# A change to a kernel

A Trainium2 kernel in raw Bass. Each change is traced through the code before it is run; then its result is given, and at the end why.

## The inputs

From the reference program:

~~~python
D_MODEL = 2048
BATCH = 1
SEQ = 256
DEPTH = 1
ATTN_WIDTH = D_MODEL // 2
ATTN_HEAD_DIM = 128
N_ATTN_HEADS = ATTN_WIDTH // ATTN_HEAD_DIM
SSM_WIDTH = D_MODEL - ATTN_WIDTH
SSM_HEAD_DIM = 64
N_SSM_HEADS = SSM_WIDTH // SSM_HEAD_DIM
N_SSM_GROUPS = 2
SSM_HEADS_PER_GROUP = N_SSM_HEADS // N_SSM_GROUPS
D_STATE = 128
SSM_CONV = 4
SSM_CHUNK = 256
SSM_CONV_CH = SSM_WIDTH + 2 * N_SSM_GROUPS * D_STATE
MOBA_BLOCK = 256
MOBA_TOPK = 3
MOBA_Q_CHUNK = 32
REL_BUCKETS = 32
REL_MAX_DIST = 128
FFN_DIM = 5632
FFN_CONV = 3
IN_COLS = 3 * ATTN_WIDTH + 2 * SSM_WIDTH + 2 * N_SSM_GROUPS * D_STATE + N_SSM_HEADS
EPS = 1e-6
D_MIX = D_MODEL
D_RWKV = D_MIX // 2
RWKV_HEAD = 64
RWKV_HEADS = D_RWKV // RWKV_HEAD
D_POOL = D_MIX - D_RWKV
POOL_WINDOWS = (2, 4, 8, 16)
N_POOL_GROUPS = len(POOL_WINDOWS)
POOL_GROUP = D_POOL // N_POOL_GROUPS
DECAY_LORA = max(32, int(round(1.8 * D_RWKV ** 0.5 / 32)) * 32)
AAA_LORA = max(32, int(round(1.8 * D_RWKV ** 0.5 / 32)) * 32)
def setup_inputs(seed=0):
    out = dict(first_inputs(seed))
    for name, value in second_inputs(seed + 1).items():
        if name != "x":
            out[name + "_2"] = value
    return out
def setup_inputs(seed=0):
    import zlib
    import numpy as np
    out = dict(_drawn_inputs(seed))
    spreads = {}
    factors = {'b_ada': 3.378,
     'norm_mix_g': 2.854,
     'attn_norm_g': 4.889,
     'conv_ssm_b': 8.0,
     'd_skip': 21.514,
     'ssm_norm_g': 4.38,
     'norm_ffn_g': 3.214,
     'conv_ffn_b': 8.0,
     'b_ada_2': 3.534,
     'w2_2': 2.808,
     'a0_2': 5.474,
     'ln_x_w_2': 5.15,
     'ln_x_b_2': 33.223,
     'pool_b_2': 21.428,
     'conv_b_2': 8.0,
     'pool_scale_2': 3.737,
     'norm2_g_2': 3.203}
    for name, (base, spread) in spreads.items():
        noise = np.random.default_rng([zlib.crc32(name.encode()), seed]).standard_normal(out[name].shape)
        drawn = base * np.exp(spread * noise) if base else spread * noise
        out[name] = jnp.asarray(drawn.astype(out[name].dtype))
    for name, factor in factors.items():
        out[name] = (out[name] * factor).astype(out[name].dtype)
    return out
~~~

## The kernel

This version passes the check below. Parts that the changes do not touch are left out, as marked.

~~~python
from contextlib import ExitStack
import numpy as np
import concourse.bass as bass
from concourse import mybir
F32 = mybir.dt.float32
F32R = mybir.dt.float32r
ALU = mybir.AluOpType
ACT = mybir.ActivationFunctionType
AX_X = mybir.AxisListType.X
P = 128
D = 2048
T = 256
KT = D // P
# ... lines 14 to 29 left out
FFN_A, FFN_B = 12, 10
UNIT = 2048
IN1, OUT1, UP1A, UP1B, IN2, OUT2, UP2A, UP2B = 0, 12, 16, 28, 38, 47, 51, 63
U_IN1 = 0
U_OUT1 = U_IN1 + 48
U_UP1A = U_OUT1 + 16
U_DN1A = U_UP1A + 4 * FFN_A
U_UP1B = U_DN1A + 2 * FFN_A
U_DN1B = U_UP1B + 4 * FFN_B
U_IN2 = U_DN1B + 2 * FFN_B
U_OUT2 = U_IN2 + 36
U_UP2A = U_OUT2 + 16
U_DN2A = U_UP2A + 4 * FFN_A
U_UP2B = U_DN2A + 2 * FFN_A
U_DN2B = U_UP2B + 4 * FFN_B
UNITS = U_DN2B + 2 * FFN_B
SHIFT_M, SCALE_M, GATE_M, SHIFT_F, SCALE_F, GATE_F = (KT * i for i in range(6))
MODS = 6 * KT
PARAMS = [("b_ada", 2 * MODS), ("mix_g", KT), ("ffn_g", KT), ("final_g", KT), ("mix_g2", KT), ("ffn_g2", KT),
          ("final_g2", KT), ("attn_g", HT), ("ssm_g", HT), ("ssm_cw", 48), ("ssm_cb", 12), ("d_skip", HT),
          ("dt_bias", 1), ("a_log", 1), ("zero", KT), ("fcw", 4 * 88), ("fcw2", 4 * 88), ("mu", 24), ("mu_tail", 3),
# ... lines 51 to 93 left out
class Steps:
# ... lines 95 to 104 left out
    def enter(self, i, first, per):
        self.base = self.off + self.k
        self.off, self.k, self.per = i * per + (self.base - per * first), 0, per
# ... lines 108 to 110 left out
def build_program(nc, a, out, stop=99, dumps=()):
    with ExitStack() as ctx:
# ... lines 113 to 138 left out
        x = sb(ctx, "x", [P, KT, T])
        with ExitStack() as under:
            u_pool = sb(under, "u_pool", [P, HT, T])
        h_hi = sb(ctx, "h_hi", [P, KT, T], F32R)
        h_lo = sb(ctx, "h_lo", [P, KT, T], F32R)
        par = sb(ctx, "par", [P, NPAR])
        mod = sb(ctx, "mod", [P, 2 * MODS])
        gain = sb(ctx, "gain", [P, KT])
# ... lines 147 to 151 left out
        ps = ctx.enter_context(nc.psum_tensor("ps", [P, 8, 512], F32))
        with ExitStack() as s:
            hid_hi = sb(s, "hid_hi", [P, 2 * FFN_A, T], F32R)
            hid_lo = sb(s, "hid_lo", [P, 2 * FFN_A, T], F32R)
# ... lines 156 to 207 left out
        scratch = nc.dram_tensor("bias_rows", [HEADS, 384], F32, kind="Internal")
# ... lines 209 to 216 left out
        sq_ready, sq_used, var_ready, root_ready, rstd_ready = (
            sem("sq_ready"), sem("sq_used"), sem("var_ready"), sem("root_ready"), sem("rstd_ready"))
        n_t, n_hi, n_lo = sem("n_t"), sem("n_hi"), sem("n_lo")
# ... lines 220 to 222 left out
        down_evac = sem("down_evac")
# ... lines 224 to 242 left out
        N_H1, N_SSM, N_ATT, N_F1, N_H2, N_POOL, N_RWKV, N_F2 = 0, 16, 24, 32, 48, 64, 72, 80
        def ada_after(pairs, i):
            return range(pairs - 4 + i, pairs - 3 + i) if 0 <= pairs - 4 + i < pairs else ()
        def bank(b, a0=0, a1=T):
            return ps[:, b, a0:a1]
        def chunk_runs(eng, c0, c1, e0, body):
            n = (c1 - c0) // 2
            if n >= 2:
                with eng.Fori(0, n) as i:
                    body(i * 2 + c0, (e0 + c0) % 2)
                    body(i * 2 + (c0 + 1), (e0 + c0 + 1) % 2)
# ... lines 254 to 259 stand in the diff
            L = dict(x=x, h_hi=h_hi, h_lo=h_lo, mod=mod, rstd=rstd, xbc=xbc, qk=qk, v_tok=v_tok, z_ssm=z_ssm, rkv=rkv, x_tok=x_tok,
                     cb_t=cb_t, dtcs=dtcs, bias=bias)
            sp.wait_ge(S("dump"), 2)
            if stop == 5:
                sp.wait_ge(x_ready, 16)
# ... lines 265 to 271 left out
        def _(sp):
            def load_w(u, slot, first=False):
                if not first:
# ... lines 275 to 282 left out
            def chunks(u0, c0, c1, p0, pairs):
                def body(c):
                    for i in range(4):
                        load_w(u0 + 4 * c + i, i)
                        for q in ada_after(pairs, i + 1):
                            load_ada(pairs * c + (p0 - pairs * c0 + q))
                if c1 - c0 >= 2:
                    with sp.Fori(c0, c1) as c:
                        body(c)
                else:
                    for c in range(c0, c1):
                        body(c)
            sp.dma_start(ada_c[:], a["c"].partition_broadcast(P)).then_inc(c_in, 16)
            def load_first_ada(q, slot, first=False):
                if not first:
# ... lines 298 to 308 left out
            with sp.Fori(1, ADA_FIRST // 4) as b:
# ... lines 310 to 314 left out
            if stop < 2:
                sp.wait_ge(n_lo, 16)
                return dump(sp)
            chunks(U_IN1, 1, 12, 32, 3)
            chunks(U_OUT1, 0, 1, 65, 3)
# ... lines 320 to 329 left out
            if stop < 4:
                sp.wait_ge(n_lo, N_F1)
                return dump(sp)
            chunks(U_OUT1, 1, 4, 68, 3)
            if stop < 5:
                return dump(sp)
            chunks(U_UP1A, 0, 1, 77, 3)
            chunks(U_UP1A, 1, 9, 80, 2)
            sp.wait_ge(ada_done, 2 * MODS)
            sp.dma_start(ada_c[:], a["c_2"].partition_broadcast(P)).then_inc(c_in, 16)
            load_ada(MODS)
            load_ada(MODS + 1)
            chunks(U_UP1A, 9, 10, 0, 0)
            chunks(U_UP1A, 10, 12, 98, 2)
            chunks(U_DN1A, 0, 6, 102, 2)
            chunks(U_UP1B, 0, 10, 114, 2)
            chunks(U_DN1B, 0, 5, 134, 2)
            if stop < 6:
                return dump(sp)
            chunks(U_IN2, 0, 1, 144, 2)
            chunks(U_IN2, 1, 9, 146, 3)
            chunks(U_OUT2, 0, 1, 170, 3)
# ... lines 352 to 354 left out
            sp.wait_ge(n_lo, N_RWKV)
# ... lines 356 to 361 left out
            with sp.Fori(1, HT // 2) as i:
                sp.wait_ge(S("lora_mm"), 2 * i)
                load_lora(i)
            if stop < 8:
                sp.wait_ge(n_lo, N_F2)
                return dump(sp)
            chunks(U_OUT2, 1, 4, 173, 3)
            chunks(U_UP2A, 0, 1, 182, 3)
            chunks(U_UP2A, 1, 8, 185, 1)
            chunks(U_UP2A, 8, 12, 0, 0)
            chunks(U_DN2A, 0, 6, 0, 0)
            chunks(U_UP2B, 0, 10, 0, 0)
            chunks(U_DN2B, 0, 5, 0, 0)
# ... lines 375 to 378 left out
        def ssm_head(pe, mm, h):
# ... lines 380 to 383 left out
            xs = slice(64 * h, 64 * h + 64)
            mm(ps[rows, 1 + j % 2, 0:T], x_tok[:, 0, xs], lm[:, h % 2, 0:T], start=True, stop=False)
            mm(ps[rows, 1 + j % 2, P:T], x_tok[:, 1, xs], lm[:, h % 2, T:384], start=False,
# ... lines 387 to 394 left out
        def wkv_pe(pe, mm, i):
# ... lines 396 to 416 left out
            for e in range(2):
# ... lines 418 to 431 left out
                if e == 0:
                    for s, g, b in both:
                        pe.wait_ge(S("rk_read"), g + 1)
                        pe.wait_ge(S("v_tok"), g + 1)
                        for n, src in enumerate((wk[s][:, 5], wk[s][:, 4])):
# ... lines 437 to 515 left out
        def _(pe):
            mm = nc.tensor.matmul
            pe.nop().then_inc(units_used, 2)
            def stat(s):
                if s:
                    pe.wait_ge(var_ready, s)
                for k in range(STATS[s]):
                    q = sq_base[s] + k
                    pe.wait_ge(sq_ready, q + 1)
                    mm(bank(0), ones[:], tmp[:, q % 4], start=k == 0, stop=k == STATS[s] - 1).then_inc(sq_used, 1)
            def three(o, hi, lo, r_hi, r_lo, first, last, **kw):
# ... lines 527 to 539 stand in the diff
                                w = slice(k * P, k * P + P)
                                last = three(bank(4 * par_ + i), w_hi[:, s, w], w_lo[:, s, w], h_hi[:, k], h_lo[:, k],
                                             k == 0, k == KT - 1)
                        elif kind == "cols":
                            for kk in range(4):
                                k = 4 * i + kk
                                for j in range(4):
                                    w = slice(kk * 512 + j * P, kk * 512 + j * P + P)
                                    last = three(bank(4 * par_ + j), w_hi[:, s, w], w_lo[:, s, w], h_hi[:, k],
                                                 h_lo[:, k], k == 0, k == KT - 1)
                        else:
                            for kk in range(4):
                                k = 4 * i + kk
                                w = slice(kk * 512, kk * 512 + 512)
                                for j in range(2):
                                    o, t = ps[:, 4 * par_ + j, :], slice(j * P, j * P + P)
                                    mm(o, h_hi[:, k, t], w_hi[:, s, w], start=k == 0, stop=False)
                                    mm(o, h_lo[:, k, t], w_hi[:, s, w], start=False, stop=False)
                                    last = mm(o, h_hi[:, k, t], w_lo[:, s, w], start=False, stop=k == KT - 1)
                        last.then_inc(units_used, 1)
                return body
            def down(u0, hc0, e_next, n):
                pe.wait_ge(act_evac, e_next + 2)
                pe.wait_ge(dve_evac, e_next + 2)
                def body(b, first=False):
                    for i in range(4):
                        pe.wait_ge(hid_lo_s, 2 * b + (hc0 + i // 2 + 1))
                        pe.wait_ge(lo_ready, 4 * b + (u0 + i + 1))
                        for j in range(16):
                            w = slice(j * P, j * P + P)
                            o = ps[:, j // 2, (j % 2) * T:(j % 2) * T + T]
                            last = three(o, w_hi[:, i % 2, w], w_lo[:, i % 2, w], at(hid_hi, 4 * b + i),
                                         at(hid_lo, 4 * b + i), first and i == 0 and j % 2 == 0, False,
                                         skip_group_check=True)
                        last.then_inc(units_used, 1)
                body(0, True)
                with pe.Fori(1, n // 4) as b:
                    body(b)
            pe.wait_ge(con_in, 48)
            stat(0)
            if stop < 2:
                return
            chunk(U_IN1, IN1, N_H1, "tile")(0, 0)
            chunk_runs(pe, 1, 10, IN1, chunk(U_IN1, IN1, N_H1, "cols"))
            chunk_runs(pe, 10, 12, IN1, chunk(U_IN1, IN1, N_H1, "tok"))
            pe.wait_ge(act_evac, OUT1 + 2)
            pe.wait_ge(dve_evac, OUT1 + 2)
# ... lines 587 to 612 left out
            stat(1)
            stat(2)
            pe.wait_ge(n_lo, N_ATT)
            for b in range(2):
# ... lines 617 to 624 left out
                for i in range(4):
                    for j, src in enumerate((256, 0, 128)):
# ... lines 627 to 629 left out
                for i in range(4):
                    h = 4 * b + i
                    mm(ps[:, i, 0:T], v_tok[:, 0, h * P:h * P + P], prob_t[:, i, 0:T], start=True, stop=False)
                    last = mm(ps[:, i, P:T], v_tok[:, 1, h * P:h * P + P], prob_t[:, i, T:384], start=False, stop=True)
                last.then_inc(S("pv"), 1)
# ... lines 635 to 648 stand in the diff
                return
            stat(6)
            chunk(U_IN2, IN2, N_H2, "tile")(0, IN2 % 2)
            chunk_runs(pe, 1, 9, IN2, chunk(U_IN2, IN2, N_H2, "cols"))
            pe.wait_ge(S("u_copied"), 2)
# ... lines 654 to 658 left out
                        last = mm(bank(2 * g + d), pool_w[:, k, g, d * P:d * P + P], u_pool[:, 2 * g + k],
                                  start=k == 0, stop=k == 1)
            last.then_inc(S("pooled"), 1)
            pe.wait_ge(wkv_con_in, 32)
            with pe.Fori(0, HT // 2) as i:
# ... lines 664 to 675 stand in the diff
            both = groups(i)
            for s, g, b in both:
                act.wait_ge(S("wk_free"), g + 1)
                nc.scalar.copy(ar[s][:, 0], at(rkv, g + 16)).then_inc(S("vc"), 1)
            for s, g, b in both:
# ... lines 681 to 734 left out
            for s, g, b in both:
                act.wait_ge(n_t, g + (N_RWKV + 1))
                nc.scalar.copy(at(h_hi, g), wtmp[s][:, 2]).then_inc(n_hi, 1)
        @block.scalar
        def _(act):
            A = nc.scalar.activation
            steps = Steps(act, act_step)
            act.nop().then_inc(act_evac, 2)
            def hi(c, i, u0):
                act.wait_ge(w_loaded[i], 16 * c + 16 * (u0 // 4 + 1 + ADA_FIRST // 4))
                act.wait_ge(units_used, 4 * c + (u0 + i + 1))
# ... lines 746 to 754 stand in the diff
                    A(tmp[:, q % 4], src, ACT.Square).then_inc(sq_ready, 1)
            def root(s):
                act.wait_ge(var_ready, s + 1)
                A(rstd[:, s % 2], rstd[:, s % 2], ACT.Sqrt).then_inc(root_ready, 1)
            def norm(n0, dst, shifts):
# ... lines 760 to 768 stand in the diff
                    evac[0](c - 1, 1 - par_)
                    hi(c, 2, u0)
                    evac[1](c - 1, 1 - par_)
# ... lines 772 to 779 stand in the diff
            zero = [pcol("zero")] * KT
            act.wait_ge(c_in, 16)
            A(ada_c[:], ada_c[:], ACT.Silu).then_inc(c_ready, 1)
            act.wait_ge(x_in, 16)
            stat(0, xs, 0)
            root(0)
            act.wait_ge(par_in, 16)
            norm(N_H1, 0, [mod[:, SHIFT_M + k:SHIFT_M + k + 1] for k in range(KT)])
# ... lines 788 to 812 left out
            for i in range(4):
                hi(0, i, U_IN1)
            for c in range(1, 12):
                hi(c, 0, U_IN1)
                hi(c, 1, U_IN1)
                in1_evac(c - 1, (c - 1) % 2)
                hi(c, 2, U_IN1)
                in1_silu(c - 1, (c - 1) % 2)
                hi(c, 3, U_IN1)
                if c == 3:
                    act.wait_ge(S("dt_in"), 1)
# ... lines 824 to 830 stand in the diff
            for g in range(2):
                act.wait_ge(S("ssm_gated"), g + 1)
                stat(1 + g, [xbc[:, 4 * g + k] for k in range(4)], N_H1 + 16)
            for g in range(2):
                root(1 + g)
            norm(N_SSM, HT, zero[:8])
# ... lines 837 to 845 left out
            stat(3, [qk[:, k] for k in range(HT)], N_ATT)
            root(3)
            norm(N_ATT, 0, zero[:8])
            def skip_evac(u0):
                def f(c, par_):
                    act.nop().then_inc(act_evac, 1)
                return (f, none, none)
            def hidden(e0, u0, hc0, par_name):
                def taps(c, par_):
                    chunk_done(c, u0)
                    for i in range(4):
                        o = 16 * c + 4 * i + 16 * (hc0 % (FFN_A + FFN_B))
                        last = A(conv_y[:, par_, i], bank(4 * par_ + i), ACT.Identity, bias=pc(par_name, o + 3),
                                 scale=pc(par_name, o + 2))
                    last.then_inc(act_evac, 1)
                def silu(c, par_):
                    act.wait_ge(dve_evac, c + (e0 + 3))
                    A(silu_g[:], conv_y[:, par_, 0:2], ACT.Silu).then_inc(hid_silu, 1)
                def upper(c, par_):
# ... lines 865 to 879 stand in the diff
            act.wait_ge(dve_evac, UP1A + 2)
            stat(4, xs, N_F1)
# ... lines 882 to 889 stand in the diff
                    hi(c, 1, u0)
                    ev[0](c - 1, 1 - par_)
                    hi(c, 2, u0)
                    ev[1](c - 1, 1 - par_)
                    hi(c, 3, u0)
                    ev[2](c - 1, 1 - par_)
                return body
            chunk_runs(act, 1, 9, UP1A, up_body(UP1A, U_UP1A, ev))
# ... lines 898 to 910 stand in the diff
            act.wait_ge(x_ready, 16)
            stat(6, xs, N_F1 + 16)
            root(6)
            norm(N_H2, 0, [mod[:, MODS + SHIFT_M + k:MODS + SHIFT_M + k + 1] for k in range(KT)])
            def in2_evac(c, par_):
                chunk_done(c, U_IN2)
                if c == 0:
                    for i, (dst, n) in enumerate(((wa_in[:], P), (g_in[:, 0], P), (g_in[0:32, 1], 32))):
                        last = A(dst, ps[0:n, 4 * par_ + i, 0:T], ACT.Identity, scale=mu1[0:n, 24 + i:25 + i])
                    last.then_inc(act_evac, 1)
                else:
                    for i in range(4):
                        j = 4 * (c - 1) + i
# ... lines 924 to 931 stand in the diff
                if c < 8:
                    in2_evac(c - 1, (IN2 + c - 1) % 2)
                hi(c, 2, U_IN2)
                if c == 1:
                    act.wait_ge(dve_evac, IN2 + 3)
# ... lines 937 to 939 left out
                hi(c, 3, U_IN2)
            for c in (7, 8):
                chunk_done(8, U_IN2)
                b = 4 * ((IN2 + c) % 2)
# ... lines 944 to 946 left out
            act.wait_ge(act_evac, OUT2 + 2)
            act.nop().then_inc(S("u_copied"), 1)
            norm(N_POOL, HT, zero[:8])
            with act.Fori(0, HT // 2) as i:
                wkv_act(act, A, i)
# ... lines 952 to 968 stand in the diff
            stt, ts, tt = V.scalar_tensor_tensor, V.tensor_scalar, V.tensor_tensor
            both = groups(i)
            LW, CS, RA, KK, KP, BT, BON, G = ([wk[s][:, j] for s in range(2)] for j in range(8))
            def all4(m):
# ... lines 973 to 1085 left out
            for s, g, b in both:
                dve.wait_ge(n_hi, g + (N_RWKV + 1))
                tt(at(h_lo, g), wtmp[s][:, 2], at(h_hi, g).bitcast(F32), ALU.subtract).then_inc(n_lo, 1)
                dve.wait_ge(n_lo, g + (N_RWKV + 1))
                dve.nop().then_inc(S("wk_free"), 1)
        @block.vector
        def _(dve):
# ... lines 1093 to 1096 left out
            def lo(c, i, u0):
                dve.wait_ge(hi_ready, 4 * c + (u0 + i + 1))
                tt(w_lo[:, i % 2], w_raw[:, i], w_hi[:, i % 2].bitcast(F32), ALU.subtract).then_inc(lo_ready, 1)
# ... lines 1100 to 1124 left out
            def norm(n0, s, src, gains, shifts, dst):
                for k0 in range(0, len(src), 4):
                    dve.wait_ge(n_lo, n0 + k0)
                    for k in range(k0, k0 + 4):
                        stt(out=tmp[:, (n0 + k) % 4], in0=src[k], scalar=gains[k], in1=rstd[:, s % 2], op0=ALU.mult,
                            op1=ALU.mult).then_inc(n_t, 1)
                    for k in range(k0, k0 + 4):
                        dve.wait_ge(n_hi, n0 + k + 1)
                        stt(out=h_lo[:, dst + k], in0=tmp[:, (n0 + k) % 4], scalar=shifts[k],
                            in1=h_hi[:, dst + k].bitcast(F32), op0=ALU.add, op1=ALU.subtract).then_inc(n_lo, 1)
            def gains_of(scale0, name):
                dve.wait_ge(mod_done, scale0 + KT)
# ... lines 1137 to 1148 stand in the diff
                    some_ada(c, 0)
                    lo(c, 1, u0)
                    evac[0](c - 1, 1 - par_)
                    some_ada(c, 1)
                    lo(c, 2, u0)
                    evac[1](c - 1, 1 - par_)
                    some_ada(c, 2)
                    lo(c, 3, u0)
# ... lines 1157 to 1165 stand in the diff
                        lo(c, i, u0)
                        if i:
                            evac[i - 1](c - 1, 1 - par_)
                return body
            def none(c, par_):
                pass
            xs = [x[:, k] for k in range(KT)]
            zero = [pcol("zero")] * KT
            dve.wait_ge(c_ready, 1)
            dve.wait_ge(par_in, 16)
            with dve.Fori(0, ADA_FIRST // 4) as b:
# ... lines 1177 to 1180 left out
            norm(N_H1, 0, xs, gains_of(SCALE_M, "mix_g"), [mod[:, SHIFT_M + k:SHIFT_M + k + 1] for k in range(KT)], 0)
# ... lines 1182 to 1229 left out
            for c in range(12):
                lo(c, 0, U_IN1)
                lo(c, 1, U_IN1)
                if c:
                    in1_evac(c - 1, (c - 1) % 2)
                ada(32 + 3 * c)
                lo(c, 2, U_IN1)
                ada(33 + 3 * c)
                lo(c, 3, U_IN1)
# ... lines 1239 to 1245 stand in the diff
            dve.wait_ge(con_in, 48)
            for g in range(2):
                tt(cb_t[:, g, 0:T], ps[:, 1 + g, 0:T], tri[:], ALU.mult)
                steps.add(tt(cb_t[:, g, T:384], ps[:, 1 + g, T:384], tri[:, 0:P], ALU.mult))
            dve.wait_ge(S("x_turned"), 1)
# ... lines 1251 to 1289 left out
            norm(N_SSM, 1, [xbc[:, k] for k in range(4)], [pcol("ssm_g", k) for k in range(4)], zero, HT)
            norm(N_SSM + 4, 2, [xbc[:, 4 + k] for k in range(4)], [pcol("ssm_g", 4 + k) for k in range(4)], zero, HT + 4)
            for b in range(2):
# ... lines 1293 to 1303 left out
                for q, (o, n) in enumerate(((0, T), (T, P))):
# ... lines 1305 to 1311 left out
                for q, (o, n) in enumerate(((0, T), (T, P))):
# ... lines 1313 to 1317 left out
            norm(N_ATT, 3, [qk[:, k] for k in range(HT)], [pcol("attn_g", k) for k in range(HT)], zero, 0)
            if stop < 4:
                return dve.nop().then_inc(S("dump"), 1)
            def add_to_x(u0, gate0):
                def f(c, par_):
                    chunk_done(c, u0)
                    for i in range(4):
                        last = stt(out=at(x, 4 * c + i), in0=bank(4 * par_ + i), scalar=col(mod, 4 * c + (gate0 + i)),
                                   in1=at(x, 4 * c + i), op0=ALU.mult, op1=ALU.add)
                    last.then_inc(dve_evac, 1)
                return (f, none, none)
            def hidden(e0, hc0, par_name):
                def taps(c, par_):
                    dve.wait_ge(act_evac, c + (e0 + 3))
                    for d in (1, 2):
                        for i in range(4):
                            o = 16 * c + 4 * i + 16 * (hc0 % (FFN_A + FFN_B))
                            last = stt(out=conv_y[:, par_, i, d:T], in0=ps[:, 4 * par_ + i, 0:T - d],
                                       scalar=pc(par_name, o + 2 - d), in1=conv_y[:, par_, i, d:T], op0=ALU.mult,
                                       op1=ALU.add)
                        if d == 1:
                            last.then_inc(hid_tap, 1)
                            dve.wait_ge(hid_tap, c + (hc0 + 1))
                    last.then_inc(dve_evac, 1)
                def product(c, par_):
                    dve.wait_ge(hid_silu, c + (hc0 + 1))
                    tt(prod[:], silu_g[:], conv_y[:, par_, 2:4], ALU.mult).then_inc(hid_prod, 1)
                def rest(c, par_):
                    dve.wait_ge(hid_hi_s, c + (hc0 + 1))
# ... lines 1347 to 1371 stand in the diff
            var(4, D)
# ... lines 1373 to 1379 stand in the diff
                ev[0](c - 1, 1 - par_)
                lo(c, 2, U_UP1A)
                ev[1](c - 1, 1 - par_)
                if pairs:
                    ada(2 * c + (98 - 18))
                lo(c, 3, U_UP1A)
                ev[2](c - 1, 1 - par_)
                if pairs:
                    ada(2 * c + (99 - 18))
            up1a_body(8, (UP1A + 8) % 2, 0)
            dve.wait_ge(c_ready, 2)
# ... lines 1391 to 1401 stand in the diff
                stt(out=x[:, k], in0=x[:, k], scalar=pcol("final_g", k), in1=rstd[:, 1], op0=ALU.mult,
                    op1=ALU.mult).then_inc(x_ready, 1)
            if stop < 6:
                return dve.nop().then_inc(S("dump"), 1)
# ... lines 1406 to 1414 left out
            norm(N_H2, 6, xs, gains_of(MODS + SCALE_M, "mix_g2"),
                 [mod[:, MODS + SHIFT_M + k:MODS + SHIFT_M + k + 1] for k in range(KT)], 0)
            def in2_evac(c, par_):
                dve.wait_ge(act_evac, IN2 + c + 3)
                if c == 0:
                    for i, (dst, n) in enumerate(((wa_in, P), (g_in[:, 0], P), (g_in[:, 1], 32))):
                        last = stt(out=dst[0:n, 1:T], in0=ps[0:n, 4 * par_ + i, 0:T - 1],
                                   scalar=pcol("mu_tail", i, rows=n), in1=dst[0:n, 1:T], op0=ALU.mult, op1=ALU.add)
                else:
                    for i in range(4):
                        j = 4 * (c - 1) + i
                        last = stt(out=rkv[:, j, 1:T], in0=ps[:, 4 * par_ + i, 0:T - 1], scalar=pcol("mu", j),
# ... lines 1427 to 1434 stand in the diff
                lo(c, 2, U_IN2)
                ada(147 + 3 * c)
                lo(c, 3, U_IN2)
                ada(148 + 3 * c)
            for c in (7, 8):
                chunk_done(8, U_IN2)
                b = 4 * ((IN2 + c) % 2)
                j = 4 * (c - 7) + 2
                V.tensor_copy(u_pool[:, j:j + 2], ps[:, b + 2:b + 4, 0:T]).then_inc(dve_evac, 1)
            dve.wait_ge(dve_evac, OUT2 + 2)
# ... lines 1445 to 1448 left out
            for n, g0 in ((1, 0), (2, 1), (4, 2), (8, 3)):
# ... lines 1450 to 1455 left out
                src, dst = dst, (pool_t2 if dst is pool_t else pool_t)
            dve.nop().then_inc(S("pool_means"), 1)
            dve.wait_ge(S("pooled"), 1)
            for k0 in (0, 4):
                dve.wait_ge(n_lo, N_POOL + k0)
                for k in range(k0, k0 + 4):
                    ts(tmp[:, (N_POOL + k) % 4], bank(k), pcol("pool_b", k), pcol("pool_s", k), ALU.add,
                       ALU.mult).then_inc(n_t, 1)
                for k in range(k0, k0 + 4):
                    dve.wait_ge(n_hi, N_POOL + k + 1)
                    tt(h_lo[:, HT + k], tmp[:, (N_POOL + k) % 4], h_hi[:, HT + k].bitcast(F32),
                       ALU.subtract).then_inc(n_lo, 1)
# ... lines 1468 to 1470 left out
            with dve.Fori(0, HT // 2) as i:
                steps.enter(i, 0, WKV_STEPS)
                wkv_dve(dve, steps, i)
                steps.leave(HT // 2)
# ... lines 1475 to 1494 stand in the diff
                stt(out=x[:, k], in0=x[:, k], scalar=pcol("final_g2", k), in1=rstd[:, 0], op0=ALU.mult,
                    op1=ALU.mult).then_inc(x_ready, 1)
        @block.gpsimd
        def _(pool):
# ... lines 1499 to 1513 left out
def _tile_units(w):
    full = np.zeros((D, 512), w.dtype)
    full[:, :w.shape[1]] = w
    return full.reshape(KT, P, 4, P).transpose(2, 1, 0, 3).reshape(4, P, UNIT)
def _cols(v):
    return v.reshape(-1, P).T
def _ffn_order(first, second):
    return np.concatenate([first.reshape(-1, 2, P), second.reshape(-1, 2, P)], 1).reshape(-1)
def lay_out(i):
# ... lines 1523 to 1525 left out
    def ffn(up, dn, order):
        u = _units(up[:, order])
        d = dn.reshape(FT, P, D)
        return [u[:4 * FFN_A], d[:2 * FFN_A], u[4 * FFN_A:], d[2 * FFN_A:]]
    stream = ([_tile_units(w_in[:, 5632:]), _units(w_in[:, 3072:4096]), _units(w_in[:, 5120:5632]),
# ... lines 1531 to 1535 left out
    w_stream = np.concatenate(stream)
    assert w_stream.shape[0] == UNITS
    ada = [i[n][0].T.reshape(MODS, P, 2, 1024).transpose(0, 2, 1, 3).reshape(2 * MODS, P, 1024)
# ... lines 1539 to 1553 left out
    for name, w, b, order in (("fcw", "conv_ffn_w", "conv_ffn_b", g_first), ("fcw2", "conv_w_2", "conv_b_2", g_second)):
# ... lines 1555 to 1564 left out
    return {
        "w_stream": w_stream, "ada_stream": np.concatenate(ada), "params": par, "consts": shape_constants(),
        "x_t": i["x"][0].T.reshape(KT, P, T).transpose(1, 0, 2), "c": i["c"], "c_2": i["c_2"],
# ... lines 1568 to 1571 left out
def kernel(**inputs):
# ... lines 1573 to 1577 left out
    for name, v in laid.items():
        v = np.ascontiguousarray(v)
        arrays[f"in_{name}"] = v
        aps[name] = nc.dram_tensor(f"in_{name}", v.shape, F32, kind="ExternalInput").ap()
    out = nc.dram_tensor("out_t", [P, KT, T], F32, kind="ExternalOutput").ap()
# ... lines 1583 to 1586 left out
~~~

## The check

Each version is built for the chip and then run in the instruction-level simulator with its race detector on. The run must end, and the outputs must be finite and agree with the reference within bounds. A version can fail by a data race, a semaphore race, a deadlock, NaN or inf, wrong values, a read of memory that it has not written, or a refusal by the build. The simulator fills memory that was never written with NaN and refuses most reads of bytes that still belong to an earlier tile.

## Change 1, to the kernel above

~~~diff
--- before.py
+++ after.py
@@ -254,6 +254,9 @@
                 c0 += 2 * n
             for c in range(c0, c1):
                 body(c, (e0 + c) % 2)
+        def down_order(e_next):
+            first = 8 * (e_next % 2)
+            return [(first + j) % KT for j in range(KT)]
         block = ctx.enter_context(nc.Block())
         def dump(sp):
             n = 0
@@ -527,13 +530,13 @@
                 mm(o, hi, r_hi, start=first, stop=False, **kw)
                 mm(o, hi, r_lo, start=False, stop=False, **kw)
                 return mm(o, lo, r_hi, start=False, stop=last, **kw)
-            def chunk(u0, e0, n0, kind):
+            def chunk(u0, e0, n0, kind, n_all=UNITS):
                 def body(c, par_):
                     pe.wait_ge(act_evac, c + (e0 + 1))
                     pe.wait_ge(dve_evac, c + (e0 + 1))
                     for i in range(4):
                         pe.wait_ge(lo_ready, 4 * c + (u0 + i + 1))
-                        pe.wait_ge(n_lo, n0 + (16 if kind == "tile" else 4 * i + 4))
+                        pe.wait_ge(n_lo, min(n0 + (16 if kind == "tile" else 4 * i + 4), n_all))
                         s = i % 2
                         if kind == "tile":
                             for k in range(KT):
@@ -635,14 +638,16 @@
             stat(3)
             if stop < 4:
                 return
-            chunk_runs(pe, 0, 4, OUT1, chunk(U_OUT1, OUT1, N_SSM, "cols"))
+            chunk_runs(pe, 0, 4, OUT1, chunk(U_OUT1, OUT1, N_ATT, "cols", N_F1))
             if stop < 5:
                 return
             stat(4)
             chunk_runs(pe, 0, FFN_A, UP1A, chunk(U_UP1A, UP1A, N_F1, "cols"))
             down(U_DN1A, 0, UP1B, 2 * FFN_A)
-            pe.wait_ge(down_evac, 1)
-            chunk_runs(pe, 0, FFN_B, UP1B, chunk(U_UP1B, UP1B, N_F1, "cols"))
+            pe.wait_ge(down_evac, 2)
+            chunk_runs(pe, 0, 1, UP1B, chunk(U_UP1B, UP1B, N_F1, "cols"))
+            pe.wait_ge(down_evac, 4)
+            chunk_runs(pe, 1, FFN_B, UP1B, chunk(U_UP1B, UP1B, N_F1, "cols"))
             down(U_DN1B, FFN_A, IN2, 2 * FFN_B)
             stat(5)
             if stop < 6:
@@ -664,12 +669,14 @@
                 wkv_pe(pe, mm, i)
             if stop < 8:
                 return
-            chunk_runs(pe, 0, 4, OUT2, chunk(U_OUT2, OUT2, N_POOL, "cols"))
+            chunk_runs(pe, 0, 4, OUT2, chunk(U_OUT2, OUT2, N_RWKV, "cols", N_F2))
             stat(7)
             chunk_runs(pe, 0, FFN_A, UP2A, chunk(U_UP2A, UP2A, N_F2, "cols"))
             down(U_DN2A, FFN_A + FFN_B, UP2B, 2 * FFN_A)
-            pe.wait_ge(down_evac, 3)
-            chunk_runs(pe, 0, FFN_B, UP2B, chunk(U_UP2B, UP2B, N_F2, "cols"))
+            pe.wait_ge(down_evac, 10)
+            chunk_runs(pe, 0, 1, UP2B, chunk(U_UP2B, UP2B, N_F2, "cols"))
+            pe.wait_ge(down_evac, 12)
+            chunk_runs(pe, 1, FFN_B, UP2B, chunk(U_UP2B, UP2B, N_F2, "cols"))
             down(U_DN2B, 2 * FFN_A + FFN_B, UP2B + FFN_B, 2 * FFN_B)
             stat(8)
         def wkv_act(act, A, i):
@@ -746,9 +753,11 @@
                 nc.scalar.copy(w_hi[:, i % 2], w_raw[:, i]).then_inc(hi_ready, 1)
             def chunk_done(c, u0):
                 act.wait_ge(units_used, 4 * c + (u0 + 4 + 2))
-            def stat(s, tiles, dst_free):
+            def stat(s, tiles, dst_free, down_done=None):
                 act.wait_ge(n_lo, dst_free)
                 for k, src in enumerate(tiles):
+                    if down_done is not None and k % 4 == 0:
+                        act.wait_ge(down_evac, down_done + k // 4 + 1)
                     q = sq_base[s] + k
                     if q >= 4:
                         act.wait_ge(sq_used, q - 3)
@@ -760,9 +769,9 @@
                 for k in range(len(shifts)):
                     act.wait_ge(n_t, n0 + k + 1)
                     A(h_hi[:, dst + k], tmp[:, (n0 + k) % 4], ACT.Identity, bias=shifts[k]).then_inc(n_hi, 1)
-            def stream(u0, e0, c0, c1, evac, tail_evac=None):
-                for i in range(4):
-                    hi(c0, i, u0)
+            def stream(u0, e0, c0, c1, evac, u_next):
+                hi(c0, 2, u0)
+                hi(c0, 3, u0)
                 def body(c, par_):
                     hi(c, 0, u0)
                     hi(c, 1, u0)
@@ -772,8 +781,10 @@
                     hi(c, 3, u0)
                     evac[2](c - 1, 1 - par_)
                 chunk_runs(act, c0 + 1, c1, e0, body)
+                hi(0, 0, u_next)
                 for f in evac:
                     f(c1 - 1, (e0 + c1 - 1) % 2)
+                hi(0, 1, u_next)
             def none(c, par_):
                 pass
             xs = [x[:, k] for k in range(KT)]
@@ -824,7 +835,9 @@
                     A(sp_w[:, 1], sp_w[:, 1], ACT.Exp).then_inc(S("dt_exp"), 1)
                     act.wait_ge(par_in, 16)
                     A(sp_w[:, 4, 0:1], pcol("a_log", rows=16), ACT.Exp).then_inc(S("dt_exp"), 1)
+            hi(0, 0, U_OUT1)
             in1_evac(11, 1)
+            hi(0, 1, U_OUT1)
             for h in range(SSM_HEADS):
                 act.wait_ge(S("decay_diff"), h + 1)
                 A(lm[:, h % 2], lm[:, h % 2], ACT.Exp).then_inc(S("decay"), 1)
@@ -865,15 +878,18 @@
                     act.wait_ge(hid_prod, c + (hc0 + 1))
                     nc.scalar.copy(hid_hi[:, bass.ds(2 * c, 2)], prod[:]).then_inc(hid_hi_s, 1)
                 return (taps, silu, upper)
-            def down(u0, n):
-                def body(b, par_):
+            def down(u0, n, u_next=None):
+                hi(0, 2, u0)
+                hi(0, 3, u0)
+                with act.Fori(1, n // 4) as b:
                     for i in range(4):
                         hi(b, i, u0)
-                with act.Fori(0, n // 4) as b:
-                    body(b, 0)
+                if u_next is not None:
+                    hi(0, 0, u_next)
+                    hi(0, 1, u_next)
             if stop < 4:
                 return act.nop().then_inc(S("dump"), 1)
-            stream(U_OUT1, OUT1, 0, 4, skip_evac(U_OUT1))
+            stream(U_OUT1, OUT1, 0, 4, skip_evac(U_OUT1), U_UP1A)
             if stop < 5:
                 act.wait_ge(dve_evac, UP1A + 2)
                 return act.nop().then_inc(S("dump"), 1)
@@ -882,8 +898,8 @@
             root(4)
             norm(N_F1, 0, [mod[:, SHIFT_F + k:SHIFT_F + k + 1] for k in range(KT)])
             ev = hidden(UP1A, U_UP1A, 0, "fcw")
-            for i in range(4):
-                hi(0, i, U_UP1A)
+            hi(0, 2, U_UP1A)
+            hi(0, 3, U_UP1A)
             def up_body(e0, u0, ev):
                 def body(c, par_):
                     hi(c, 0, u0)
@@ -898,13 +914,14 @@
             act.wait_ge(c_in, 32)
             A(ada_c[:], ada_c[:], ACT.Silu).then_inc(c_ready, 1)
             chunk_runs(act, 9, 12, UP1A, up_body(UP1A, U_UP1A, ev))
+            hi(0, 0, U_DN1A)
             for f in ev:
                 f(11, (UP1A + 11) % 2)
-            down(U_DN1A, 2 * FFN_A)
-            stream(U_UP1B, UP1B, 0, FFN_B, hidden(UP1B, U_UP1B, FFN_A, "fcw"))
-            down(U_DN1B, 2 * FFN_B)
-            act.wait_ge(down_evac, 2)
-            stat(5, xs, N_F1 + 16)
+            hi(0, 1, U_DN1A)
+            down(U_DN1A, 2 * FFN_A, U_UP1B)
+            stream(U_UP1B, UP1B, 0, FFN_B, hidden(UP1B, U_UP1B, FFN_A, "fcw"), U_DN1B)
+            down(U_DN1B, 2 * FFN_B, U_IN2)
+            stat(5, [x[:, k] for k in down_order(IN2)], N_F1 + 16, down_done=4)
             root(5)
             if stop < 6:
                 return act.nop().then_inc(S("dump"), 1)
@@ -924,8 +941,8 @@
                         last = A(rkv[:, j], bank(4 * par_ + i), ACT.Identity, scale=mu1[:, j:j + 1])
                     last.then_inc(act_evac, 1)
             act.wait_ge(S("mu1"), 1)
-            for i in range(4):
-                hi(0, i, U_IN2)
+            hi(0, 2, U_IN2)
+            hi(0, 3, U_IN2)
             for c in range(1, 9):
                 hi(c, 0, U_IN2)
                 hi(c, 1, U_IN2)
@@ -952,17 +969,18 @@
             act.wait_ge(n_lo, N_F2)
             if stop < 8:
                 return act.nop().then_inc(S("dump"), 1)
-            stream(U_OUT2, OUT2, 0, 4, skip_evac(U_OUT2))
+            hi(0, 0, U_OUT2)
+            hi(0, 1, U_OUT2)
+            stream(U_OUT2, OUT2, 0, 4, skip_evac(U_OUT2), U_UP2A)
             act.wait_ge(dve_evac, UP2A + 2)
             stat(7, xs, N_F2)
             root(7)
             norm(N_F2, 0, [mod[:, MODS + SHIFT_F + k:MODS + SHIFT_F + k + 1] for k in range(KT)])
-            stream(U_UP2A, UP2A, 0, FFN_A, hidden(UP2A, U_UP2A, FFN_A + FFN_B, "fcw2"))
-            down(U_DN2A, 2 * FFN_A)
-            stream(U_UP2B, UP2B, 0, FFN_B, hidden(UP2B, U_UP2B, 2 * FFN_A + FFN_B, "fcw2"))
+            stream(U_UP2A, UP2A, 0, FFN_A, hidden(UP2A, U_UP2A, FFN_A + FFN_B, "fcw2"), U_DN2A)
+            down(U_DN2A, 2 * FFN_A, U_UP2B)
+            stream(U_UP2B, UP2B, 0, FFN_B, hidden(UP2B, U_UP2B, 2 * FFN_A + FFN_B, "fcw2"), U_DN2B)
             down(U_DN2B, 2 * FFN_B)
-            act.wait_ge(down_evac, 4)
-            stat(8, xs, N_F2 + 16)
+            stat(8, [x[:, k] for k in down_order(0)], N_F2 + 16, down_done=12)
             root(8)
         def wkv_dve(dve, steps, i):
             V = nc.vector
@@ -1137,12 +1155,18 @@
                 steps.link(stt(out=gain[:], in0=mod[:, scale0:scale0 + KT], scalar=1.0, in1=pcol(name, 0, KT),
                                op0=ALU.add, op1=ALU.mult))
                 return [gain[:, k:k + 1] for k in range(KT)]
-            def stream(u0, e0, c0, c1, evac, p0, pairs, last=True):
+            def finish(c, e0, evac, u_next):
+                lo(0, 0, u_next)
+                for f in evac:
+                    f(c, (e0 + c) % 2)
+                lo(0, 1, u_next)
+            def stream(u0, e0, c0, c1, evac, p0, pairs, u_next=None):
                 def some_ada(c, i):
                     for q in ada_after(pairs, i):
                         ada(pairs * c + (p0 - pairs * c0 + q))
                 for i in range(4):
-                    lo(c0, i, u0)
+                    if i >= 2:
+                        lo(c0, i, u0)
                     some_ada(c0, i)
                 def body(c, par_):
                     lo(c, 0, u0)
@@ -1157,9 +1181,8 @@
                     evac[2](c - 1, 1 - par_)
                     some_ada(c, 3)
                 chunk_runs(dve, c0 + 1, c1, e0, body)
-                if last:
-                    for f in evac:
-                        f(c1 - 1, (e0 + c1 - 1) % 2)
+                if u_next is not None:
+                    finish(c1 - 1, e0, evac, u_next)
             def plain_body(u0, evac):
                 def body(c, par_):
                     for i in range(4):
@@ -1239,7 +1262,9 @@
                 ada(34 + 3 * c)
                 if c == 5:
                     softplus()
+            lo(0, 0, U_OUT1)
             in1_evac(11, 1)
+            lo(0, 1, U_OUT1)
             dve.wait_ge(S("dt_turned"), 1)
             V.tensor_copy(dt_tok[:].rearrange("p a h -> p (a h)"), ps[:, 0, 0:64]).then_inc(S("dt_tok"), 1)
             dve.wait_ge(S("cb"), 1)
@@ -1347,25 +1372,30 @@
                     tt(hid_lo[:, bass.ds(2 * c, 2)], prod[:], hid_hi[:, bass.ds(2 * c, 2)].bitcast(F32),
                        ALU.subtract).then_inc(hid_lo_s, 1)
                 return (taps, product, rest)
-            def down(u0, n, gate0, p0, pairs):
-                def body(b, pairs):
+            def down(u0, n, gate0, p0, pairs, e_next, done, u_next=None):
+                def body(b, first):
                     for i in range(4):
-                        lo(b, i, u0)
+                        if i >= first:
+                            lo(b, i, u0)
                         for q in ada_after(pairs, i):
                             ada(pairs * b + (p0 + q))
-                body(0, pairs)
+                body(0, 2)
                 with dve.Fori(1, n // 4) as b:
-                    body(b, pairs)
+                    body(b, 0)
+                if u_next is not None:
+                    lo(0, 0, u_next)
                 dve.wait_ge(units_used, u0 + n + 2)
                 dve.wait_ge(mod_done, gate0 + KT)
-                for j in range(KT):
+                for k, j in enumerate(down_order(e_next)):
                     last = stt(out=x[:, j], in0=ps[:, j // 2, (j % 2) * T:(j % 2) * T + T], scalar=mod[:, gate0 + j:gate0 + j + 1],
                                in1=x[:, j], op0=ALU.mult, op1=ALU.add)
-                last.then_inc(down_evac, 1)
-                dve.wait_ge(down_evac, DOWN_NO[u0])
-            DOWN_NO = {U_DN1A: 1, U_DN1B: 2, U_DN2A: 3, U_DN2B: 4}
+                    if k % 4 == 3:
+                        last.then_inc(down_evac, 1)
+                if u_next is not None:
+                    lo(0, 1, u_next)
+                dve.wait_ge(down_evac, done)
             dve.wait_ge(mod_done, GATE_M + KT)
-            stream(U_OUT1, OUT1, 0, 4, add_to_x(U_OUT1, GATE_M), 68, 3)
+            stream(U_OUT1, OUT1, 0, 4, add_to_x(U_OUT1, GATE_M), 68, 3, U_UP1A)
             if stop < 5:
                 return dve.nop().then_inc(S("dump"), 1)
             dve.wait_ge(dve_evac, UP1A + 2)
@@ -1373,7 +1403,7 @@
             inverse(4)
             norm(N_F1, 4, xs, gains_of(SCALE_F, "ffn_g"), [mod[:, SHIFT_F + k:SHIFT_F + k + 1] for k in range(KT)], 0)
             ev = hidden(UP1A, 0, "fcw")
-            stream(U_UP1A, UP1A, 0, 8, ev, 80, 2, last=False)
+            stream(U_UP1A, UP1A, 0, 8, ev, 80, 2)
             def up1a_body(c, par_, pairs=2):
                 lo(c, 0, U_UP1A)
                 lo(c, 1, U_UP1A)
@@ -1391,11 +1421,10 @@
             ada(MODS)
             ada(MODS + 1)
             chunk_runs(dve, 9, 12, UP1A, up1a_body)
-            for f in ev:
-                f(11, (UP1A + 11) % 2)
-            down(U_DN1A, 2 * FFN_A, GATE_F, 104, 2)
-            stream(U_UP1B, UP1B, 0, FFN_B, hidden(UP1B, FFN_A, "fcw"), 116, 2)
-            down(U_DN1B, 2 * FFN_B, GATE_F, 136, 2)
+            finish(11, UP1A, ev, U_DN1A)
+            down(U_DN1A, 2 * FFN_A, GATE_F, 104, 2, UP1B, 4, U_UP1B)
+            stream(U_UP1B, UP1B, 0, FFN_B, hidden(UP1B, FFN_A, "fcw"), 116, 2, U_DN1B)
+            down(U_DN1B, 2 * FFN_B, GATE_F, 136, 2, IN2, 8, U_IN2)
             var(5, D)
             inverse(5)
             for k in range(KT):
@@ -1427,8 +1456,9 @@
                                    in1=rkv[:, j, 1:T], op0=ALU.mult, op1=ALU.add)
                 last.then_inc(dve_evac, 1)
             for c in range(9):
-                lo(c, 0, U_IN2)
-                lo(c, 1, U_IN2)
+                if c:
+                    lo(c, 0, U_IN2)
+                    lo(c, 1, U_IN2)
                 if 0 < c < 8:
                     in2_evac(c - 1, (IN2 + c - 1) % 2)
                 ada(146 + 3 * c)
@@ -1475,20 +1505,21 @@
             if stop < 8:
                 return dve.nop().then_inc(S("dump"), 1)
             dve.wait_ge(mod_done, MODS + GATE_M + KT)
-            stream(U_OUT2, OUT2, 0, 4, add_to_x(U_OUT2, MODS + GATE_M), 173, 3)
+            lo(0, 0, U_OUT2)
+            lo(0, 1, U_OUT2)
+            stream(U_OUT2, OUT2, 0, 4, add_to_x(U_OUT2, MODS + GATE_M), 173, 3, U_UP2A)
             dve.wait_ge(dve_evac, UP2A + 2)
             var(7, D)
             inverse(7)
             norm(N_F2, 7, xs, gains_of(MODS + SCALE_F, "ffn_g2"),
                  [mod[:, MODS + SHIFT_F + k:MODS + SHIFT_F + k + 1] for k in range(KT)], 0)
             ev = hidden(UP2A, FFN_A + FFN_B, "fcw2")
-            stream(U_UP2A, UP2A, 0, 7, ev, 185, 1, last=False)
+            stream(U_UP2A, UP2A, 0, 7, ev, 185, 1)
             chunk_runs(dve, 7, 12, UP2A, plain_body(U_UP2A, ev))
-            for f in ev:
-                f(11, (UP2A + 11) % 2)
-            down(U_DN2A, 2 * FFN_A, MODS + GATE_F, 0, 0)
-            stream(U_UP2B, UP2B, 0, FFN_B, hidden(UP2B, 2 * FFN_A + FFN_B, "fcw2"), 0, 0)
-            down(U_DN2B, 2 * FFN_B, MODS + GATE_F, 0, 0)
+            finish(11, UP2A, ev, U_DN2A)
+            down(U_DN2A, 2 * FFN_A, MODS + GATE_F, 0, 0, UP2B, 12, U_UP2B)
+            stream(U_UP2B, UP2B, 0, FFN_B, hidden(UP2B, 2 * FFN_A + FFN_B, "fcw2"), 0, 0, U_DN2B)
+            down(U_DN2B, 2 * FFN_B, MODS + GATE_F, 0, 0, 0, 16)
             var(8, D)
             inverse(8)
             for k in range(KT):
~~~

### Trace

1. Hunks in order.
- `down_order(e_next)`: new order of the 16 output tiles, starting at 0 or 8.
- PE `chunk`: `n_all` caps the `n_lo` wait. OUT1 moves to `N_ATT`/`N_F1` and OUT2 to `N_RWKV`/`N_F2`.
- PE waits on `down_evac`: 2 then 4 around UP1B chunk 0, 10 then 12 around UP2B chunk 0.
- ACT `stat`: optional `down_done`, one `down_evac` wait per four tiles.
- ACT `stream`, `down`, IN1 tail, IN2 head: units 0 and 1 of the next phase are split earlier (`w_hi`, `hi_ready`); at the OUT2 head they are only written out before `stream`.
- ACT `stat(5)` and `stat(8)`: tiles in `down_order`, with the whole-phase `down_evac` waits removed.
- DVE `finish`, `stream`, `down`, heads and tails: the same regrouping for `w_lo`/`lo_ready`. The down evacuation runs in `down_order` with four increments of `down_evac`, and ends with `dve.wait_ge(down_evac, done)`.

2. `down_order`: UP1B = 28 gives first = 0, so order 0..15. IN2 = 47 is odd, giving 8..15 then 0..7. UP2B = 63-12+12 needs care: the tuple gives UP2A = 51 and UP2B = 63, which is odd, so the order is 8..15, 0..7. The final call passes 0, so order 0..15.

3. `n_lo` waits. "cols" unit i reads h tiles 4i..4i+3. Attention's `norm(N_ATT, ..., 0)` writes tiles 0..7 at counts 25..32, and the SSM norms write tiles 8..15 at counts 17..24. OUT1 now waits min(24+4i+4, 32) = 28, 32, 32, 32. Unit 0 needs tiles 0..3, available at 28; unit 1 needs 32; unit 2 needs 20 and unit 3 needs 24. For OUT2, RWKV counts from 72, so the waits are 76, 80, 80, 80. ACT also waits `n_lo` at N_F2 = 80 before `hi(0, 0, U_OUT2)`, so all tiles exist before any OUT2 weight does.

4. `down_evac` totals. `if k % 4 == 3` fires at k = 3, 7, 11, 15, four per down: 4, 8, 12, 16. The `done` arguments are 4, 8, 12, 16. All increments come from VectorE, a strict FIFO by the Trainium skill's queue description, so each threshold has one increment that meets it.

5. PE entry into UP1B. Chunk 0 has par 28 % 2 = 0, banks 0..3. Two increments cover j = 0..7, banks j // 2 = 0..3; wait 2 matches. Chunk 1 uses banks 4..7 behind wait 4. `chunk_runs(pe, 1, 10, 28)` has n = 4, pairs (1,2)..(7,8) with parities 1,0, then c = 9 with parity 1. UP2B: chunk 0 has par 1, banks 4..7; increments 9 and 10 cover j = 8..15, also banks 4..7. Wait 10 matches, and 12 covers the rest.

6. Each unit must be split exactly once, in order. Take DN1A: ACT does hi 0 before the last hidden evacuation and hi 1 after, then 2 and 3 inside `down`, then `Fori(1, 6)`, then UP1B units 0 and 1. DVE does lo 0 and 1 in `finish`, `body(0, 2)` for 2 and 3, b = 1..5, lo(0,0,UP1B), evacuation, lo(0,1,UP1B). `stream` continues with 2 and 3 on both engines. UP1A: OUT1's stream supplies 0 and 1 on both. IN2: ACT resumes at 2; DVE skips 0 and 1 with `if c:`. OUT2 and DN2B balance too.

7. Can the early splits deadlock? `hi(0, 1, UP1B)` waits `units_used` >= u0+2, which the initial 2 and DN1A's last unit reach without any evacuation. PE can run all of DN1A, because its lo units precede the DVE wait `units_used, u0 + n + 2`. PE then waits `down_evac` 2, which VectorE raises after lo(0,0,UP1B); that needs ACT's hi(0,0,UP1B) and SP's load, neither of which waits for the down evacuation. In `finish`, lo(0,0,DN1A) needs hi(0,0,DN1A), issued by ACT before its own last evacuation. PE's consumption two units back completes without that evacuation. There is no cycle.

8. The ada stream: DN1B consumes 136..145. In its last trip ada(144) follows lo(4,2), while SP loads 144 after U_IN2 units 0 and 1, whose raw slots were freed by units 0 and 1 of that trip. `some_ada` positions after lo 2 and 3 are unchanged.

9. `stat(5)` loses its full wait. What does that wait protect? Not only x. PE's stat writes `mm(bank(0), ones[:], tmp[:, q % 4], start=k == 0, ...)`, and PE's `down` leaves tiles 0 and 1 in bank 0: `ps[:, j // 2, (j % 2) * T:...]`. Run it for DN1B, with `down_evac` at 4 beforehand. DVE reads j = 8, 9, 10, 11 (banks 4, 5) and count 5 arrives. ACT's first wait is `down_done + k // 4 + 1` = 4+0+1 = 5; it squares x[:, 8] and increments `sq_ready`. PE's stat(5) waits `var_ready` >= 5, which concerns var(4) long before, and `sq_ready` >= `sq_base[5]`+1. Both are then met, so it writes bank 0 columns 0..255 with start set. DVE reads bank 0 only at k = 8 and 9 (j = 0, 1), after count 6.

10. Does another wait hold PE back? Between `down(U_DN1B, FFN_A, IN2, 2 * FFN_B)` and `stat(5)` nothing is printed, and `down`'s own waits on `act_evac`/`dve_evac` stand at its start. The new `down_evac` waits surround UP1B and UP2B only. So the write of tile 0's place is unordered with DVE's read of it. PE needs one Square and DVE still has four tiles before j = 0, so the overwrite can really come first. The Trainium skill also warns that a TensorE write and a VectorE access in one bank and quadrant collide.

11. `stat(8)` for contrast: order 0..15, first threshold 13 after j = 0..3, banks 0 and 1 read; PE's bank 0 is free. This one closes with `down_order(0)`. PE's IN2 chunk 0 uses banks 4..7 and follows norm(N_H2), which follows all of DN1B's evacuation.

12. `stat(5)` as a reader of x: groups 5..8 match 8..11, 12..15, 0..3, 4..7, so the Square inputs are ordered. The `tmp` reuse keeps `sq_used`. The left-out lines for buffer placement cannot be judged here.

13. Forecast: the one fault found is the PE write of bank 0 in `stat(5)` against DVE's evacuation of tiles 0 and 1 in DN1B, ordered on no schedule. The race detector should report it before values are compared; wrong values would be the fallback.

Verdict before the run: it fails with a data race (chance of passing: 4 in 100).

### Result

The version passed the check.

## Why change 1 passed

A near version failed with a data race:

~~~text
PsumBankConflict: PSUM bank conflict (core 0): DVE READ(ps) and the earlier PE WRITE(ps) both use PSUM bank 0, partitions 0-31, and nothing orders them: the earlier instruction is PE instruction #2275 and engine DVE is only synchronized with PE instructions through #2272.
Prior Instruction I-2739 :  PE Matmult out=[dt.float32@ps_set:[[4096, 128], [1, 256]]] in=[dt.float32r@h_hi_set:[[4096, 128], [1, 256]], dt.float32r@w_lo_set:[[4096, 128], [1, 128]]] start_tensor_calc=False stop_tensor_calc=False tile_size=(128, 128) tile_position=(0, 0) 
[cut]
~~~

From that version to this one:

~~~diff
--- before.py
+++ after.py
@@ -531,5 +531,5 @@
                 mm(o, hi, r_lo, start=False, stop=False, **kw)
                 return mm(o, lo, r_hi, start=False, stop=last, **kw)
-            def chunk(u0, e0, n0, kind):
+            def chunk(u0, e0, n0, kind, n_all=UNITS):
                 def body(c, par_):
                     pe.wait_ge(act_evac, c + (e0 + 1))
@@ -537,5 +537,5 @@
                     for i in range(4):
                         pe.wait_ge(lo_ready, 4 * c + (u0 + i + 1))
-                        pe.wait_ge(n_lo, n0 + (16 if kind == "tile" else 4 * i + 4))
+                        pe.wait_ge(n_lo, min(n0 + (16 if kind == "tile" else 4 * i + 4), n_all))
                         s = i % 2
                         if kind == "tile":
@@ -639,5 +639,5 @@
             if stop < 4:
                 return
-            chunk_runs(pe, 0, 4, OUT1, chunk(U_OUT1, OUT1, N_SSM, "cols"))
+            chunk_runs(pe, 0, 4, OUT1, chunk(U_OUT1, OUT1, N_ATT, "cols", N_F1))
             if stop < 5:
                 return
@@ -670,5 +670,5 @@
             if stop < 8:
                 return
-            chunk_runs(pe, 0, 4, OUT2, chunk(U_OUT2, OUT2, N_POOL, "cols"))
+            chunk_runs(pe, 0, 4, OUT2, chunk(U_OUT2, OUT2, N_RWKV, "cols", N_F2))
             stat(7)
             chunk_runs(pe, 0, FFN_A, UP2A, chunk(U_UP2A, UP2A, N_F2, "cols"))
~~~

The easiest break is the start of OUT1. `hi(0, 0, U_OUT1)` and `lo(0, 0, U_OUT1)` now run before attention, so `lo_ready` no longer shows that the attention norm is over. Before the change it did, since both engines split those units after `norm(N_ATT, ...)`.

The near version waits with `N_SSM`: unit 0 needs only `n_lo` 20, which the SSM norm meets. After `stat(3)` TensorE can then write bank 0 (OUT1 = 12, parity 0) while VectorE still has the statistic to read there. The message fits: the PE write takes `h_hi` and `w_lo` with 256 columns, the third product of `three`, and #2275 is three past #2272, likely the last matmul of `stat(3)`. Tiles 0 to 3 of `h_hi` would also be old.

Here `chunk(U_OUT1, OUT1, N_ATT, "cols", N_F1)` waits for 28, 32, 32, 32. Count 28 comes from VectorE after attention's `rstd`, hence after that read. The cap matters: uncapped, unit 2 would wait for 36, which the FFN norm gives only after OUT1 (not run).

The rule, one bank and quadrant for one engine at a time unless ordered, is in the message and the Trainium skill's PSUM page. `stat(5)` is safe: IN2 is 38, so its order starts at tile 0.

On a chip. No chip run of this version is shown, and a pass in the simulator leaves that open.

The trace in hindsight. Step 2 is wrong: it says IN2 = 47 is odd. The printed tuple `IN1, OUT1, UP1A, UP1B, IN2, OUT2, UP2A, UP2B = 0, 12, 16, 28, 38, 47, 51, 63` gives IN2 = 38; 47 is OUT2. The value was assumed without pairing names with numbers.

`down_order(IN2)` is therefore 0 to 15. Step 9 falls with it: count 5 arrives after j = 0..3, so banks 0 and 1 have been read before ACT's first Square lets TensorE write bank 0. Steps 10 and 13 fall too. Step 12's groups are 0..3, 4..7, 8..11, 12..15. Step 11 is also wrong on IN2 chunk 0: parity 0, banks 0 to 3; its ordering through the norm still holds.

Step 3 computed the right `n_lo` waits but treated them only as guards of the `h` tiles. It did not ask what else they order once the splits move ahead, namely the bank 0 read of statistic 3.

To carry over. When weight splitting moves ahead of a norm, check which remaining wait still orders the next matmul after the norm's tiles and after the statistic's PSUM read. When a bank order depends on a constant's parity, pair each name with its value in the printed tuple first.
